# A change to a kernel

A Trainium2 kernel in Tile. Each change is traced through the code before it is run; then its result is given, and at the end why.

## The inputs

From the reference program:

~~~python
D_MODEL = 1024
BATCH = 1
SEQ = 256
DEPTH = 2
GRID_W = 64
EPS = 1e-6
NA_HEADS = 8
NA_HEAD_DIM = 64
NA_WIN_R = 8
NA_WIN_C = 16
NA_QCOLS = 16
NA_KCOLS = 2 * NA_WIN_C
GLA_HEADS = 4
GLA_DK = 64
GLA_DV = 128
GLA_GATE_RANK = 16
GLA_GATE_TAU = 16.0
GLA_CHUNK = 64
MLA_HEADS = 4
MLA_Q_RANK = 256
MLA_KV_RANK = 256
MLA_NOPE = 128
MLA_ROPE = 64
MLA_V = 128
MLA_QBLOCK = 128
ROPE_THETA = 10000.0
D_FF = 2816
N_BRANCH = 3
NA_W = NA_HEADS * NA_HEAD_DIM
GLA_QK_W = GLA_HEADS * GLA_DK
GLA_V_W = GLA_HEADS * GLA_DV
MLA_QK_HEAD = MLA_NOPE + MLA_ROPE
MLA_V_W = MLA_HEADS * MLA_V
IN_SPLITS = (NA_W, NA_W, NA_W,
             GLA_QK_W, GLA_QK_W, GLA_V_W, GLA_V_W, GLA_GATE_RANK, GLA_GATE_RANK,
             MLA_Q_RANK, MLA_KV_RANK, MLA_ROPE,
             N_BRANCH * D_MODEL)
D_IN = 6752
HEAD_DIM = 64
D_MIX = D_MODEL
FOX_HEADS = D_MIX // (4 * HEAD_DIM)
FOX_WIDTH = FOX_HEADS * HEAD_DIM
CONV_CH = D_MIX // 4
CONV_TAPS = 31
NSA_HEADS = D_MIX // (2 * HEAD_DIM)
def setup_inputs(seed=0):
    out = dict(first_inputs(seed))
    for name, value in second_inputs(seed + 1).items():
        if name != "x":
            out[name + "_2"] = value
    return out
def setup_inputs(seed=0):
    import zlib
    import numpy as np
    out = dict(_drawn_inputs(seed))
    spreads = {}
    factors = {'na_q_norm': 7.321,
     'na_k_norm': 7.357,
     'na_rpb': 3.915,
     'gla_gf_bias': 3.577,
     'gla_gb_bias': 3.606,
     'mla_cq_norm': 8.0,
     'mla_ckv_norm': 8.0,
     'mla_q_norm': 8.0,
     'mla_k_norm': 8.0,
     'norm_g_2': 6.583,
     'conv_b_2': 6.529,
     'conv_ln_g_2': 8.0,
     'conv_ln_b_2': 8.0,
     'cmp_pe_k_2': 8.0,
     'cmp_pe_v_2': 4.428,
     'final_g_2': 7.493,
     'gla_gb_up': 2.815}
    for name, (base, spread) in spreads.items():
        noise = np.random.default_rng([zlib.crc32(name.encode()), seed]).standard_normal(out[name].shape)
        drawn = base * np.exp(spread * noise) if base else spread * noise
        out[name] = jnp.asarray(drawn.astype(out[name].dtype))
    for name, factor in factors.items():
        out[name] = (out[name] * factor).astype(out[name].dtype)
    return out
~~~

## The kernel

This version passes the check below. Parts that the changes do not touch are left out, as marked.

~~~python
from contextlib import ExitStack
import numpy as np
import concourse.bass as bass
import concourse.tile as tile
from concourse import mybir
from concourse.masks import make_identity
F32 = mybir.dt.float32
F32R = mybir.dt.float32r
BF16 = mybir.dt.bfloat16
U32 = mybir.dt.uint32
AF = mybir.ActivationFunctionType
OP = mybir.AluOpType
AX = mybir.AxisListType
P = 128
T = 256
D = 1024
KD = 8
FF = 2816
NF = 22
W2CUT = ((0, 7), (7, 7), (14, 8))
# ... lines 21 to 27 stand in the diff
        self.at, self.parts, self.n = {}, [], 0
    def add(self, name, a):
        a = np.asarray(a, np.float32).reshape(P, -1)
        self.at[name] = (self.n, self.n + a.shape[1])
        self.parts.append(a)
        self.n += a.shape[1]
# ... lines 34 to 94 left out
def lay(I):
    I = {k: np.asarray(v) for k, v in I.items()}
    A = {}
    A["x"] = I["x"][0].T.reshape(KD, P, T).transpose(1, 0, 2)
    f13, f2 = [], []
    for l in range(2):
        for f in ("ffn1", "ffn2"):
            w = np.stack([I[f + "_w1"][l].reshape(KD, P, NF, P), I[f + "_w3"][l].reshape(KD, P, NF, P)])
            f13.append(w.transpose(3, 0, 2, 1, 4).reshape(2 * NF, P, KD * P))
            w = I[f + "_w2"][l].reshape(NF, P, KD, P)
            f2.append(w.transpose(2, 1, 0, 3).reshape(KD, P, FF))
    A["f13"], A["f2"] = np.stack(f13), np.stack(f2)
    def aform(w, per):
        n = w.shape[1]
        return w.reshape(KD // per, per, P, n).transpose(0, 2, 1, 3).reshape(KD // per, P, per * n)
# ... lines 110 to 115 left out
    for l in range(2):
# ... lines 117 to 127 left out
        mG.append(bform(col(12), 1).reshape(3, KD, P, 1024))
# ... lines 129 to 195 left out
def fl(a):
    n = len(a.shape)
    return a if n == 2 else a.rearrange("p a b -> p (a b)" if n == 3 else "p a b c -> p (a b c)")
def cut(a, n):
    return a.rearrange("p (n d) -> p n d", n=n)
def wide(a, n):
    return a.unsqueeze(2).broadcast_to([a.shape[0], a.shape[1], n])
def over(a, n):
    return a.unsqueeze(1).broadcast_to([a.shape[0], n, a.shape[1]])
def tok(tb):
    return slice(tb * P, (tb + 1) * P)
class Kernel:
    LOOK = 2
    def __init__(s, es, tc, i, names, dump=None):
        s.tc, s.nc, s.i, s.names, s.dump = tc, tc.nc, i, names, dump or (lambda *a: None)
        s.V, s.A, s.G, s.T = tc.nc.vector, tc.nc.scalar, tc.nc.gpsimd, tc.nc.tensor
        s.cp = es.enter_context(tc.tile_pool(name="cp", bufs=1))
        s.wp = es.enter_context(tc.tile_pool(name="wp", bufs=2))
# ... lines 214 to 220 stand in the diff
        return s.kp.tile(shape, dt, tag=tag, name=tag, bufs=bufs)
    def K2(s, name, shape, dt=F32):
        return s.kp.tile(shape, dt, tag="k2", name=name, bufs=12)
    def B4(s, name, shape, dt=F32):
        return s.kp.tile(shape, dt, tag="b4", name=name, bufs=13)
    def M2(s, name, shape, dt=F32):
# ... lines 227 to 233 left out
    def stream(s, slabs):
        s.slabs, s.loaded, s.ready, s.pos = slabs, [], [], 0
# ... lines 236 to 248 left out
    def convert(s, n=1):
# ... lines 250 to 264 left out
        if n > 1:
            s.todo += [lambda f=f, p=p: f(*p) for p in parts for f in (high, low)]
        else:
            s.todo += [lambda f=f: [f(*p) for p in parts] for f in (high, low)]
        s.ready.append((H, L))
    def flush(s):
        while s.todo:
            s.todo.pop(0)()
    def start(s, g, load):
# ... lines 274 to 281 left out
        for k in range(KD):
            s.xn(k, g())
            if k in (0, 3):
                s.todo.pop(0)()
                s.todo.pop(0)()
        s.convert(2)
        s.flush()
    def take(s, ahead=True):
        s.flush()
        r = s.ready.pop(0)
# ... lines 292 to 297 left out
    def spawn(s, gen, delay=2):
        t = [s.now + delay, gen]
        s.tasks.append(t)
        return t
    def tick(s):
        s.now += 1
        if s.todo:
            s.todo.pop(0)()
        for t in list(s.tasks):
            if t[0] <= s.now and t in s.tasks:
                s.step(t)
    def step(s, t):
        d = next(t[1], None)
        if d is None:
            s.tasks.remove(t)
        else:
            t[0] = s.now + d
    def begin(s, gen):
# ... lines 316 to 321 stand in the diff
        while s.busy(ts):
            s.tick()
    def mm3(s, out, lh, ll, rh, rl, start, stop):
        s.T.matmul(out, lh, rh, start=start, stop=False)
        s.T.matmul(out, lh, rl, start=False, stop=False)
        s.T.matmul(out, ll, rh, start=False, stop=stop)
# ... lines 328 to 330 left out
    def rs(s, out, ss, n):
        s.G.tensor_scalar(out, ss, 1.0 / n, EPS, OP.mult, OP.add)
        s.G.tensor_tensor(out, out, s.mhalf[:, : out.shape[-1]], OP.pow)
# ... lines 334 to 342 left out
    def xss(s, k):
        if k == 0:
            s.ss = s.W("ss", [P, T], bufs=1)
            s.G.tensor_tensor(s.ss, s.xT[:, k], s.xT[:, k], OP.mult)
        else:
            q = s.W("sq256", [P, T])
            s.G.tensor_tensor(q, s.xT[:, k], s.xT[:, k], OP.mult)
            s.G.tensor_tensor(s.ss, s.ss, q, OP.add)
    def stats(s, delay=3):
        ss = s.ss
        m, rb = s.m, s.rb = s.W("m", [P, 2]), s.W("rb", [P, T])
        def run():
            p = s.S()
            for tb in range(2):
                s.T.matmul(p[:, tb:tb + 1], ss[:, tok(tb)], s.ones[:, :1], start=True, stop=True)
            yield 1
# ... lines 359 to 364 stand in the diff
                s.V.tensor_scalar(dg[:, tb], s.ident, m[:, tb:tb + 1], None, OP.mult)
            yield 1
            p = s.S()
            for tb in range(2):
# ... lines 369 to 374 stand in the diff
        ps = [s.D(), s.D()]
        for k0 in range(0, KD, per):
            H, L = s.take()
            for tb in range(2):
                o, t = ps[tb][:, :cols], tok(tb)
                for kk in range(per):
                    k, c = k0 + kk, slice(kk * cols, (kk + 1) * cols)
                    s.T.matmul(o, s.xh[:, k, t], H[:, c], start=(k == 0), stop=False)
                    s.T.matmul(o, s.xh[:, k, t], L[:, c], start=False, stop=False)
# ... lines 384 to 390 stand in the diff
            a = slice((at * nk + k) * P, (at * nk + k + 1) * P)
            s.mm3(out, H[:, a], L[:, a], xh(k), xl(k), k == 0, k == nk - 1)
            if k % 4 == 3:
                s.tick()
    def col2(s, late=False):
        p = s.D()
        if not late:
            for c in range(2):
                s.col(p[:, c * T:(c + 1) * T], KD, lambda k: s.xh[:, k], lambda k: s.xl[:, k])
            return p
        ws = [s.take(), s.take(False)]
        for ks in (range(6), range(6, KD)):
            for c, (H, L) in enumerate(ws):
                for k in ks:
                    a = tok(k)
                    s.mm3(p[:, c * T:(c + 1) * T], H[:, a], L[:, a], s.xh[:, k], s.xl[:, k], c + k == 0, c * k == KD - 1)
# ... lines 407 to 410 left out
    def out_proj(s, scale, nextg, first, wait=lambda: None):
        ps = [s.D(), s.D(), s.D(), s.S()]
        for half in (first, 1 - first):
            if half != first:
                wait()
            for j in range(4):
# ... lines 417 to 424 left out
                if j < 3:
                    x = fl(s.xT[:, 2 * j:2 * j + 2])
# ... lines 427 to 434 left out
    def after(s, f, a, b):
# ... lines 436 to 439 left out
        s.begin(run())
    def ffn(s, nextg, delay=3, late=True):
# ... lines 442 to 444 left out
        def gated(f, p):
            while s.busy([s.stat]):
# ... lines 447 to 454 left out
        for f in range(NF):
            s.begin(gated(f, s.col2(late and f == 0)))
        for m in range(KD):
# ... lines 458 to 467 left out
            s.V.scalar_tensor_tensor(s.xT[:, m], t, 0.5, s.xT[:, m], OP.mult, OP.add)
            nextg(m)
    def na_norm(s, g):
        def ev(ps):
            z, sq = ([s.K2(a, [P, 512]) for _ in range(2)] for a in ("z", "sq"))
# ... lines 473 to 482 stand in the diff
            yield 4
            for tb in range(2):
                s.V.tensor_tensor(cut(z[tb], 8), cut(z[tb], 8), wide(r[:, 8 * tb:8 * tb + 8], 64), OP.mult)
            yield 2
            pt = [s.trans(z[tb], 4) for tb in range(2)]
# ... lines 488 to 490 left out
        return ev
    def na_k(s, l):
# ... lines 493 to 495 left out
            s.A.activation(s.kbd[0:64, :, 0, tok(tb)], pt[0:64], AF.Copy, scale=gk[0:64])
            s.V.tensor_scalar(s.kbd[64:128, :, 1, tok(tb)], pt[64:128], gk[64:128], None, OP.mult)
        return s.group(512, 2, s.na_norm(g))
    def na_q(s, l):
        s.na_qT = s.B4("na_qT", [P, 4, T])
# ... lines 501 to 512 stand in the diff
        s.nc.gpsimd.dma_start(bias.rearrange("p h r c -> p (h r c)"), s.i["rpb"][l, pair])
        for h in range(2):
            s.G.tensor_tensor(bias[:, h], bias[:, h], over(s.c("window"), 6), OP.add)
        return bias
    def heads_t(s, Ps):
# ... lines 518 to 531 left out
        s.A.activation(ts[0][:, :w], pts[0][:, :w], AF.Copy)
        s.V.tensor_copy(ts[1][:, :w], pts[1][:, :w])
        return ts
    def na_pair(s, l, pair, bias, y):
        ps = [s.S(), s.S()]
        for tb in range(2):
# ... lines 538 to 544 stand in the diff
        yield 1
        o = s.S()
        for kb in range(2):
            for h in range(2):
                hd = 2 * pair + h
                s.T.matmul(o[h * 64:(h + 1) * 64, :T], s.na_v[:, kb, hd * 64:(hd + 1) * 64], PT[h][:, kb * T:(kb + 1) * T], start=(kb == 0), stop=(kb == 1))
        yield 2
        s.split(y[0][:, pair], y[1][:, pair], o[:, :T])
    def weights(s, ps, ws, bias, gates=None, act=False):
        sts, es, scs = [], [], []
        for tb in range(2):
# ... lines 556 to 561 left out
        for tb in range(2):
# ... lines 563 to 567 left out
        yield from s.normalise(es, sts, ws, gates, act)
        return es
    def normalise(s, es, sts, ws, gates=None, act=False):
        for tb in range(2):
# ... lines 572 to 576 left out
        for tb in range(2):
# ... lines 578 to 583 left out
    def plain_weights(s, ps):
        es, sts = [], [s.W("st", [P, 4], bufs=8) for _ in range(2)]
        for tb in range(2):
            s.V.tensor_reduce(sts[tb][:, :2], cut(ps[tb], 2), AX.X, OP.max, negate=True)
        yield 1
        for tb in range(2):
# ... lines 590 to 594 left out
        yield from s.normalise(es, sts, (T, T))
        return es
    def mla_c(s, l):
        s.cTh, s.cTl = s.B4("cTh", [P, 4, T], F32R), s.B4("cTl", [P, 4, T], F32R)
        def ev(ps):
            z, sq = ([s.K2(a, [P, 512]) for _ in range(2)] for a in ("z", "sq"))
            ss, r = s.W("ss16", [P, 16]), s.W("r16", [P, 16])
            for tb in range(2):
                s.A.activation(z[tb], ps[tb], AF.Copy, scale=s.m[:, tb:tb + 1])
# ... lines 604 to 609 stand in the diff
                s.V.tensor_tensor(cut(z[tb], 2), cut(z[tb], 2), wide(r[:, 2 * tb:2 * tb + 2], T), OP.mult)
            yield 2
            pt = [s.trans(z[tb], 4) for tb in range(2)]
            yield 2
            for tb in range(2):
                s.split(s.cTh[:, :, tok(tb)], s.cTl[:, :, tok(tb)], cut(pt[tb], 4))
        return s.group(512, 2, ev)
    def misc(s, l):
        p = s.D()
# ... lines 619 to 630 stand in the diff
        s.tab = {}
        for nm in ("k", "q"):
            g = s.p1("m%sr" % nm)
            if nm == "k":
                g2 = s.W("mkr2", [P, 64], bufs=1)
                s.G.tensor_scalar(g2, g, sc, None, OP.mult)
                g = g2
            C, Sn = s.W("tabC" + nm, [P, 2, 64], bufs=1), s.W("tabS" + nm, [P, 2, 64], bufs=1)
            lo, hi = slice(0, 32), slice(32, 64)
            s.G.tensor_tensor(C[:, :, lo], co, over(g[:, lo], 2), OP.mult)
            s.G.tensor_tensor(C[:, :, hi], co, over(g[:, hi], 2), OP.mult)
            s.G.tensor_tensor(Sn[:, :, lo], si, over(g[:, hi], 2), OP.mult)
            s.G.tensor_scalar(Sn[:, :, lo], Sn[:, :, lo], -1.0, None, OP.mult)
            s.G.tensor_tensor(Sn[:, :, hi], si, over(g[:, lo], 2), OP.mult)
            s.tab[nm] = (C, Sn)
        s.mgk = s.W("mgk", [P, 1])
        s.V.tensor_scalar(s.mgk, s.p1("mq"), s.p1("mk"), sc, OP.mult, OP.mult)
    def mla_kr(s, l):
        s.mla_tables(l)
        s.krs, s.kro = s.W("krs", [P, 2]), s.W("kro", [P, 2, 64], bufs=1)
        pk = s.S()
        for tb in range(2):
            s.T.transpose(pk[:, tb * 64:(tb + 1) * 64], s.misc_sb[64:128, tok(tb)], s.ident[64:128, 64:128])
        yield 2
        kr = s.W("kr", [P, 2, 64], bufs=1)
        s.A.activation(fl(kr), pk[:, :P], AF.Copy)
# ... lines 657 to 663 stand in the diff
        s.mla_v = s.B4("mla_v", [P, 2, 512])
        r = []
        def up(ps, n, k0):
            H, L = s.take()
            for tb in range(2):
                for k in range(2):
# ... lines 670 to 674 left out
        def r_ev(pr):
            s.A.activation(fl(zr), pr, AF.Copy)
            yield 2
            s.A.activation(fl(sr), fl(zr), AF.Square)
        def q_ev(tb, pn):
            z, sq = s.K2("z", [P, 4, P]), s.K2("sq", [P, 4, P])
            s.A.activation(fl(z), pn, AF.Copy)
            yield 2
            s.A.activation(sq, z, AF.Square)
            yield 2
            ss, r4 = s.W("ss8", [P, 8], bufs=4), s.W("r4", [P, 4], bufs=4)
            s.V.tensor_reduce(ss[:, :4], sq, AX.X, OP.add)
            s.V.tensor_reduce(ss[:, 4:], cut(sr[:, tb], 4), AX.X, OP.add)
# ... lines 688 to 697 stand in the diff
            yield 2
            s.A.activation(s.qnT[:, :, tok(tb)], cut(pt, 4), AF.Copy)
            s.A.activation(s.qrT[:, :, tok(tb)], cut(pu[:, :T], 2), AF.Copy)
        def k_ev(tb, pn):
            z, sq = s.K2("z", [P, 4, P]), s.K2("sq", [P, 4, P])
            s.A.activation(fl(z), pn, AF.Copy)
# ... lines 704 to 706 left out
            ss, r4 = s.W("ss8", [P, 8], bufs=4), s.W("r4", [P, 4], bufs=4)
            s.V.tensor_reduce(ss[:, :4], sq, AX.X, OP.add)
            s.V.tensor_scalar(ss[:, :4], ss[:, :4], s.krs[:, tb:tb + 1], None, OP.add)
            s.rs(r4, ss[:, :4], 192)
            ro = s.K2("ro", [P, 4, 64])
            s.G.tensor_tensor(ro, s.kro[:, tb:tb + 1].broadcast_to([P, 4, 64]), wide(r4, 64), OP.mult)
            yield 2
            s.V.tensor_tensor(z, z, wide(r4, P), OP.mult)
            yield 2
            pt, pu = s.trans(fl(z), 4), s.trans(fl(ro), 2)
# ... lines 717 to 724 left out
        s.begin(r_ev(pr))
        ps = [s.D(), s.D()]
        up(ps, 512, 0)
        for tb in range(2):
            r.append(s.begin(q_ev(tb, ps[tb])))
        ps = [s.D(), s.D()]
        up(ps, 512, 2)
        for tb in range(2):
            s.V.tensor_copy(s.mla_v[:, tb], ps[tb])
        ps = [s.D(), s.D()]
        up(ps, 512, 2)
        for tb in range(2):
            r.append(s.begin(k_ev(tb, ps[tb])))
        return r
    def mla_pair(s, l, pair, y):
        ps = [s.S(), s.S()]
        for tb in range(2):
            s.T.matmul(ps[tb], s.qrT[:, pair, tok(tb)], fl(s.rbd[:, pair]), start=True, stop=False)
            for h in range(2):
                hd = 2 * pair + h
# ... lines 745 to 751 stand in the diff
        yield 1
        o = s.S()
        for h in range(2):
            for kb in range(2):
                s.T.matmul(o[:, h * T:(h + 1) * T], s.mla_v[:, kb, tok(2 * pair + h)], PT[h][:, kb * T:(kb + 1) * T], start=(kb == 0), stop=(kb == 1))
        yield 2
        a = slice(2 * pair, 2 * pair + 2)
        s.split(fl(y[0][:, a]), fl(y[1][:, a]), o)
    def gla_qk(s, l):
        s.qd, s.kd = s.B4("qd", [P, 2, 4, 2, 64]), s.B4("kd", [P, 2, 4, 2, 64])
        m8 = s.W("m8", [P, 2])
        s.V.tensor_scalar(m8, s.m, 0.125, None, OP.mult)
        def qk(ps):
            for tb in range(2):
# ... lines 766 to 773 stand in the diff
        def r(ps):
# ... lines 775 to 787 stand in the diff
        gf = g.rearrange("p b h r d -> p b (h r d)")
        ps = [s.S(), s.S()]
        for tb in range(2):
            s.T.matmul(ps[tb], s.misc_sb[:, tok(tb)], s.big[:, :512], start=True, stop=True)
        yield 2
        u, a = ([s.K2(n, [P, 512]) for _ in range(2)] for n in ("u", "a"))
        for tb in range(2):
# ... lines 795 to 798 left out
        for tb in range(2):
            s.A.activation(a[tb], a[tb], AF.Exp)
            yield 1
        for tb in range(2):
            s.A.activation(a[tb], a[tb], AF.Ln, bias=s.one)
            yield 2
        for tb in range(2):
            s.V.scalar_tensor_tensor(gf[:, tb], u[tb], 0.0, a[tb], OP.min, OP.subtract)
    def gla(s, l, y, group):
# ... lines 808 to 811 left out
        def decays(tb):
# ... lines 813 to 828 left out
            s.G.tensor_tensor(fr(kend), fr(s.kd), ec, OP.mult)
            pq, pk = s.trans(fr(s.qd), 4), s.trans(fr(s.kd), 4)
            yield 2
            s.V.tensor_tensor(fl(qe[:, tb]), pq, E, OP.mult)
            s.V.tensor_tensor(fl(ke[:, tb]), pk, En, OP.mult)
        d = []
        for tb in range(2):
            d.append(s.begin(decays(tb)))
            yield 4
        while s.busy(d):
            yield 2
        st = [s.B4("gst", [P, 2, 4, P]) for _ in range(2)]
        S = lambda h: st[h // 2][:, h % 2]
        for x in st:
            s.G.memset(x[0:64, :, 0], 0.0)
            s.G.memset(x[64:128, :, 3], 0.0)
        f, b = slice(0, 64), slice(64, 128)
        def states(hp):
            U = [s.S(), s.S()]
            for h in range(2):
                for c in range(4):
                    half, tb, hh = c % 2, c // 2, 2 * hp + h
                    r = (f, b)[half]
                    s.T.matmul(U[half][:, tok(h * 2 + tb)], kend[r, tb, hh].rearrange("p r d -> p (r d)"), s.gv[r, tb, tok(hh)], start=True, stop=True)
# ... lines 853 to 863 left out
        def intra(tb):
# ... lines 865 to 869 left out
            s.V.copy_predicated(s.at[:, tb], over(s.msk[:, :P], 4), cut(pf, 4))
            s.V.copy_predicated(s.at[:, tb], over(s.msk[:, P:], 4), cut(pb, 4))
        d = []
        for x in (states(0), intra(0), states(1), intra(1)):
            d.append(s.begin(x))
            yield 2
        while s.busy(d):
            yield 2
        def result(tb):
            o = s.S()
            for h in range(4):
                s.T.matmul(o[:, tok(h)], s.at[:, tb, h], s.gv[:, tb, tok(h)], start=True, stop=False)
# ... lines 882 to 889 left out
            ss, r4 = s.W("ss8", [P, 8], bufs=4), s.W("r4", [P, 4], bufs=4)
            s.V.tensor_reduce(ss[:, :4], cut(sq, 4), AX.X, OP.add)
            s.rs(r4, ss[:, :4], 128)
            yield 2
            s.V.tensor_tensor(cut(n, 4), cut(t, 4), wide(r4, P), OP.mult)
# ... lines 895 to 898 left out
        for tb in range(2):
            group.append(s.begin(result(tb)))
            yield 2
    def gates(s):
# ... lines 903 to 905 left out
        s.V.tensor_tensor(cut(z, 2), cut(p, 2), over(s.rb, 2), OP.mult)
        s.A.activation(h, z, AF.Tanh, scale=0.5)
        return h
    def branch(s, b, y, tasks):
        for half in range(2):
            gs = [s.gates(), s.gates()]
            s.need(tasks)
            for c2 in range(2):
# ... lines 914 to 922 left out
                if b == 1:
                    s.G.tensor_tensor(mx, mx, t, OP.add)
                else:
                    s.V.tensor_tensor(mx, mx, t, OP.add)
                    a = slice(2 * c2, 2 * c2 + 2)
                    s.begin(s.split_late(fl(s.mh[half][:, a]), fl(s.ml[half][:, a]), mx))
# ... lines 929 to 932 left out
        s.V.tensor_tensor(l, src, h.bitcast(F32), OP.subtract)
    def mix(s, l, nextg):
        s.big = s.W("big", [P, 1024], bufs=1)
        s.nc.gpsimd.dma_start(s.big, s.i["up"][l])
        s.stats()
        tc_ = s.mla_c(l)
# ... lines 939 to 945 stand in the diff
        y_mla, y_na, y_gla = [], [], []
        g_mla, g_na, g_gla = [], [], []
        ready = []
# ... lines 949 to 954 stand in the diff
                yield 4
            while "na" not in ready or s.busy(na):
                yield 2
            y_na.extend(s.Y())
            b = s.na_bias(l, 0)
            for p in range(4):
                g_na.append(s.begin(s.na_pair(l, p, b, y_na)))
# ... lines 962 to 964 left out
            while "g" not in ready or s.busy([t_g]):
# ... lines 966 to 970 left out
        lt = s.spawn(launch())
# ... lines 972 to 974 left out
        ready.append("na")
        s.need([s.gla_vr(l)])
        ready.append("g")
        s.mixed = [s.B4("mixed", [P, 1024]) for _ in range(2)]
        s.branch(0, y_mla, g_mla)
        s.branch(1, y_na, g_na)
        s.mh = [s.B4("mh", [P, 4, T], F32R) for _ in range(2)]
# ... lines 982 to 988 stand in the diff
            s.V.tensor_tensor(cut(z, 2), cut(p, 2), over(s.rb, 2), OP.mult)
# ... lines 990 to 995 stand in the diff
        z, h, a = (s.K2(n, [P, 512]) for n in ("z", "th", "a"))
        s.cwh = s.W("cwh", [P, 62], bufs=1)
        s.G.tensor_scalar(s.cwh, s.p2("cw"), 0.5, None, OP.mult)
        s.V.tensor_tensor(cut(z, 2), cut(pb, 2), over(s.rb, 2), OP.mult)
# ... lines 1000 to 1006 stand in the diff
            y, w = s.ypad[:, c, t:t + T], s.cwh[:, c * 31 + t:c * 31 + t + 1]
            if t == 0:
# ... lines 1009 to 1015 stand in the diff
        for tb in range(2):
            for c in range(2):
                s.T.transpose(pt[:, tok(2 * tb + c)], acc[:, c, tok(tb)], s.ident)
        yield 2
        yn = s.K2("yn", [P, 512])
        mv, r = s.W("mv", [P, 2, 2]), s.W("lnr", [P, 2])
        bs = s.W("bs", [P, 2, s.nc.vector.BN_STATS_DIM])
        ch = lambda a, j: a[:, j * T:(j + 1) * T]
        for tb in range(2):
            s.V.bn_stats(bs[:, tb], ch(pt, tb))
            s.V.bn_aggr(mv[:, tb], bs[:, tb])
        s.G.tensor_scalar(r, mv[:, :, 1], EPS, None, OP.add)
        s.G.tensor_tensor(r, r, s.mhalf[:, :2], OP.pow)
        for tb in range(2):
            s.V.tensor_scalar(ch(yn, tb), ch(pt, tb), mv[:, tb, 0:1], r[:, tb:tb + 1], OP.subtract, OP.mult)
        yield 2
        pt = s.D()
        for tb in range(2):
            for c in range(2):
                s.T.transpose(pt[:, tok(2 * c + tb)], yn[:, tok(2 * tb + c)], s.ident)
        yield 2
        z, h = s.K2("z", [P, 512]), s.K2("th", [P, 512])
        for c in range(2):
            s.A.activation(ch(z, c), ch(pt, c), AF.Identity, scale=s.p2("lg")[:, c:c + 1], bias=s.p2("lb")[:, c:c + 1])
        s.A.activation(h, z, AF.Tanh, scale=0.5)
        yield 2
        s.V.scalar_tensor_tensor(z, h, 1.0, z, OP.add, OP.mult)
        s.cvh, s.cvl = s.K2("cvh", [P, 2, T], F32R), s.K2("cvl", [P, 2, T], F32R)
        s.split(fl(s.cvh), fl(s.cvl), z)
    def conv_out(s, l):
# ... lines 1046 to 1050 left out
        s.V.scalar_tensor_tensor(y, p, 0.25, fl(s.cg), OP.mult, OP.mult)
        s.split(fl(s.mh[0][:, 2:4]), fl(s.ml[0][:, 2:4]), y)
    def rope2(s, x, n, co, si, w=P):
        t, u = s.W("r2t", [P, 8, 16]), s.W("r2u", [P, 8, 16])
        b = lambda a: over(a[:w], n)
        s.G.tensor_tensor(t[:w, :n], x[:, :, 0:16], b(co), OP.mult)
        s.G.tensor_tensor(u[:w, :n, 0:8], x[:, :, 8:16], b(si[:, 0:8]), OP.mult)
        s.G.tensor_tensor(u[:w, :n, 8:16], x[:, :, 0:8], b(si[:, 8:16]), OP.mult)
        s.G.tensor_tensor(x[:, :, 0:16], t[:w, :n], u[:w, :n], OP.add)
    def cs2(s, tb):
        return tuple(s.c(a)[:, tb * 16:(tb + 1) * 16] for a in ("cos2", "sin2"))
    def nsa_k(s, l):
# ... lines 1063 to 1068 stand in the diff
                s.A.activation(fl(k), ps[tb][:, :T], AF.Copy, scale=m)
                s.V.scalar_tensor_tensor(u[:, tb], ps[tb][:, 256:260], m, s.p2("foxb"), OP.mult, OP.add)
# ... lines 1071 to 1076 stand in the diff
            k2 = []
            for tb in range(2):
                k = s.K2("nk2", [P, 4, 2, 64])
                s.V.tensor_copy(k, ks[tb].unsqueeze(2).broadcast_to([P, 4, 2, 64]))
                k2.append(fl(k))
            a = s.W("lfa", [P, 8])
            s.V.scalar_tensor_tensor(a, fl(u), -1.0, fl(u), OP.mult, OP.min)
# ... lines 1084 to 1086 left out
            s.V.scalar_tensor_tensor(fl(s.lf), fl(u), 0.0, a, OP.min, OP.subtract)
# ... lines 1088 to 1093 left out
        return s.group(284, 2, ev)
    def nsa_q(s, l):
        m8 = s.W("m8", [P, 2])
        s.V.tensor_scalar(m8, s.m, 0.125, None, OP.mult)
        s.nqT = s.B4("nqT", [P, 4, T])
        def ev(ps):
            q = [s.K2("nq", [P, 8, 64]) for _ in range(2)]
# ... lines 1101 to 1107 stand in the diff
                s.A.activation(s.nqT[:, :, tok(tb)], cut(pt[tb], 4), AF.Copy)
        return s.group(512, 2, ev)
    def cmp_in(s, l):
        p = s.col2()
        kv = s.K2("z", [P, 2, T])
        b = s.B4("x2", [P, 2, 512])
        s.x2 = [b[:, j] for j in range(2)]
        def run():
            while s.busy([s.stat]):
                yield 2
            s.V.tensor_tensor(kv, cut(p, 2), over(s.rb, 2), OP.mult)
            yield 2
            for j, nm in enumerate("kv"):
                x2 = s.x2[j][:, :480].rearrange("p (g n o) -> p g n o", g=2, n=15)
                s.G.memset(s.x2[j][:, 480:], 0.0)
                pe = cut(s.p2("pe" + nm), 2)
                for g in range(2):
                    r = slice(g * 64, (g + 1) * 64)
                    for h in range(2):
                        s.V.tensor_tensor(x2[h * 64:(h + 1) * 64, g], kv[r, j, 16 * h:16 * h + 240].rearrange("p (n o) -> p n o", n=15), over(pe[r, h], 15), OP.add)
                yield 2
        return s.begin(run())
    def cmp_hidden(s, l):
# ... lines 1131 to 1163 left out
        for c in range(2):
            for g in range(2):
                s.V.tensor_copy(s.hTd[:, c, g, :, 0:15], over(hg[:, c, g], 4))
# ... lines 1167 to 1173 left out
        s.G.tensor_copy(k2[:30], kc[:30].broadcast_to([30, 2, 64]))
        o = s.S()
        for g in range(2):
            for c in range(2):
                s.T.matmul(o[:, g * 64:(g + 1) * 64], fl(s.hTd[:, c, g]), w2[:, c, 64:], start=(c == 0), stop=(c == 1))
        yield 2
        s.vbd = s.M2("vbd", [P, 2, 4, 64])
        for g in range(2):
            s.V.tensor_tensor(s.vbd[:, g], over(o[:, g * 64:(g + 1) * 64], 4), cut(s.big[:, 256:512], 4), OP.mult)
        o = s.S()
        s.T.transpose(o[:, :30], fl(k2[:30]), s.ident[:30, :30])
# ... lines 1185 to 1189 left out
    def cmp_heads(s, tb):
        ps = s.S()
        for pair in range(4):
            s.T.matmul(ps[:, pair * 64:(pair + 1) * 64], s.nqT[:, pair, tok(tb)], s.kcz[:, pair // 2], start=True, stop=True)
        yield 2
        c = lambda nm: over(cut(s.c(nm), 2)[:, tb], 8)
# ... lines 1196 to 1199 left out
        s.G.tensor_tensor(s3, s3, wide(st[:, 0], 32), OP.subtract)
        yield 2
        s.A.activation(sc, sc, AF.Exp)
        s.G.tensor_tensor(s3, s3, c("cmpmul"), OP.mult)
# ... lines 1204 to 1208 left out
        s.V.tensor_tensor(s3, s3, wide(st[:, 1], 32), OP.mult)
# ... lines 1210 to 1213 left out
    def fox_qk(s, l):
        s.fqT = s.M2("fqT", [P, 2, T])
        p = s.col2()
        s.V.scalar_tensor_tensor(s.fqT, cut(p, 2), 0.125, over(s.rb, 2), OP.mult, OP.mult)
        p = cut(s.col2(), 2)
        for h in range(2):
            r = slice(h * 64, (h + 1) * 64)
            s.V.tensor_tensor(s.rbd[r, :, h], p[r], over(s.rb[r], 2), OP.mult)
    def fox_bias(s, l):
# ... lines 1223 to 1229 left out
        s.G.tensor_copy(lb, s.lf.unsqueeze(3).broadcast_to([P, 2, 4, P]))
        yield 4
        cq = s.W("cq", [P, 2, 4])
        s.V.tensor_copy(fl(cq), pq[:, :8])
        for hp in range(2):
            pc = s.S()
            for h in range(2):
                hh, o = 2 * hp + h, h * T
                s.T.matmul(pc[:, o:o + T], lb[:, 0, hh], cum[:, 0], start=True, stop=False)
                s.T.matmul(pc[:, o + P:o + T], lb[:, 1, hh], cum[:, 1, P:T], start=False, stop=True)
            yield 2
            for h in range(2):
                hh, o = 2 * hp + h, h * T
                s.V.scalar_tensor_tensor(s.fb0[:, hh], pc[:, o:o + P], cq[:, 0, hh:hh + 1], s.c("causal")[:, P:T], OP.subtract, OP.add)
                s.V.scalar_tensor_tensor(s.fb1[:, hh], pc[:, o:o + T], cq[:, 1, hh:hh + 1], s.c("causal"), OP.subtract, OP.add)
# ... lines 1245 to 1253 left out
    def fox_pair(s, l, pair):
        ws = (P, T)
        ps = [s.S(), s.S()]
        for tb in range(2):
            s.T.matmul(ps[tb][:, :2 * ws[tb]], s.fqT[:, pair, tok(tb)], s.rbd[:, pair, :, :ws[tb]], start=True, stop=True)
        yield 2
        es = yield from s.weights(ps, ws, lambda tb, h: (s.fb1 if tb else s.fb0)[:, 2 * pair + h], act=True)
        yield 1
        pts = s.causal_t(es)
# ... lines 1263 to 1268 stand in the diff
                hd = 2 * pair + h
                s.T.matmul(y[h * 64:(h + 1) * 64, kb * P:T], s.nv[:, kb, hd * 64:(hd + 1) * 64], ts[h][:, kb * T:kb * P + T], start=(kb == 0), stop=(kb == 1))
        yield 2
        z = s.K2("z", [P, T])
        s.V.scalar_tensor_tensor(z, y[:, :T], 0.5, s.fg[:, pair], OP.mult, OP.mult)
        s.split(s.mh[0][:, pair], s.ml[0][:, pair], z)
    def nsa_pair(s, l, pair, br, kept):
        g, ws = pair // 2, (P, T)
        ps = [s.S(), s.S()]
        for tb in range(2):
            s.T.matmul(ps[tb][:, :2 * ws[tb]], s.nqT[:, pair, tok(tb)], s.kbd[:, 2 * br + g, :, :ws[tb]], start=True, stop=True)
        yield 2
        gates = [cut(s.gs[:, tb], 8)[:, 2 * pair:2 * pair + 2, 1 + br] for tb in range(2)]
        es = yield from s.weights(ps, ws, lambda tb, h: s.c("causal")[:, P - tb * P:], gates, True)
        yield 1
        pts = s.causal_t(es)
        yield 1
        kept[(pair, br)] = s.evac_t(pts, 384, br == 0)
        yield 1
# ... lines 1288 to 1294 stand in the diff
        for b in range(2):
            ts = kept.pop((pair, b))
            for kb in range(2):
                for h in range(2):
                    v = s.nv[:, kb, 256 + b * P + g * 64:256 + b * P + (g + 1) * 64]
                    s.T.matmul(y[h * 64:(h + 1) * 64, kb * P:T], v, ts[h][:, kb * T:kb * P + T], start=False, stop=(b + kb == 2))
        yield 2
        z = s.K2("z", [P, T])
        s.V.scalar_tensor_tensor(z, y[:, :T], 0.5, s.ng[:, pair], OP.mult, OP.mult)
        s.split(s.mh[1][:, pair], s.ml[1][:, pair], z)
    def hybrid(s, l, nextg):
        s.big = s.W("big", [P, 1024], bufs=1)
# ... lines 1307 to 1321 stand in the diff
            b = s.begin(s.fox_bias(l))
            while s.busy([t_q]):
                yield 1
            for br in range(2):
                for pair in range(4):
                    nsa.append(s.begin(s.nsa_pair(l, pair, br, kept)))
                    yield STAGGER
                while "fox" not in ready or s.busy([b]):
                    yield 1
                for pair in range(2 if br == 0 else 0):
                    fox.append(s.begin(s.fox_pair(l, pair)))
                    yield STAGGER
        def compressed():
            while s.busy([t_q, t_c]):
                yield 1
            for tb in range(2):
                s.pc.append(s.begin(s.cmp_heads(tb)))
                yield STAGGER
        lt = s.spawn(launch())
        s.spawn(compressed())
# ... lines 1342 to 1356 stand in the diff
        s.out_proj(1.0, nextg, 0, lambda: s.need(Live(lambda: [lt] + nsa)))
    def final(s, out):
        sq = s.K2("sqf", [P, 2, T])
        s.A.activation(fl(sq), fl(s.xT[:, 6:8]), AF.Square)
        p = s.S()
        parts = (s.ss, sq[:, 0], sq[:, 1])
        for tb in range(2):
            for j, a in enumerate(parts):
                s.T.matmul(p[:, tb:tb + 1], a[:, tok(tb)], s.ones[:, :1], start=(j == 0), stop=(j == 2))
        for k in range(KD):
# ... lines 1367 to 1369 left out
        s.G.tensor_tensor(m, m, s.mhalf[:, :2], OP.pow)
        dg = s.W("dg", [P, 2, P], bufs=1)
        for tb in range(2):
            s.V.tensor_scalar(dg[:, tb], s.ident, m[:, tb:tb + 1], None, OP.mult)
        p = s.S()
        for tb in range(2):
            s.T.matmul(p[:, tok(tb)], s.ones, dg[:, tb], start=True, stop=True)
        for j in range(4):
            a = slice(2 * j, 2 * j + 2)
            o = s.K2("o", [P, 2, T])
            s.V.tensor_tensor(o, s.xT[:, a], over(p[:, :T], 2), OP.mult)
# ... lines 1381 to 1386 left out
def setup(s):
    nc, i = s.nc, s.i
    s.xT = s.C("xT", [P, KD, T])
    s.xh, s.xl = s.C("xh", [P, KD, T], F32R), s.C("xl", [P, KD, T], F32R)
    s.ident = s.C("ident", [P, P])
    make_identity(nc, s.ident)
    s.ones = s.C("ones", [P, P])
    nc.gpsimd.memset(s.ones, 1.0)
    s.one = s.ones[:, :1]
    s.mhalf = s.C("mhalf", [P, 16])
    nc.gpsimd.memset(s.mhalf, -0.5)
    s.A.activation(s.W("ms", [P, 2]), s.mhalf[:, :2], AF.Copy)
def setup_late(s):
    nc, i = s.nc, s.i
    cst = s.C("cst", [P, i["cst"].shape[1]])
    s.c = lambda n: cst[:, s.names["_cst"][n][0]:s.names["_cst"][n][1]]
    s.msk = s.C("msk", [P, 2 * P], U32)
    s.kbd = s.C("kbd", [P, 4, 2, T])
    s.rbd = s.C("rbd", [P, 2, 2, T])
    s.zero = s.C("zero", [P, 1084])
    s.at = s.zero[:, :1024].rearrange("p (b h t) -> p b h t", b=2, h=4)
    s.kcz = s.C("kcz", [P, 2, 64])
# ... lines 1409 to 1417 left out
def emit(tc, i, out, names, dump=None, stop=None, first=True):
    with ExitStack() as es:
# ... lines 1420 to 1430 left out
        add = lambda src, cols, gain=None: slabs.append((src, cols, gain))
        def ffn_slabs(j):
            for f in range(2 * NF):
                add(i["f13"][j, f], 1024)
            for m in range(KD):
                for k, n in W2CUT:
                    add(i["f2"][j, m][:, k * P:(k + n) * P], n * P)
        for l in range(2 if first else 0):
            ffn_slabs(2 * l)
            group = lambda g: [add(i["mA"][l, g, h], 1024) for h in range(4)]
            gain = lambda n, l=l: (lambda: [col(0, l, n)[:, k:k + 1] for k in range(2)])
            group(0)
            add(i["mM"][l], 1024)
            group(3)
# ... lines 1445 to 1448 left out
            for g in (1, 4, 2, 5, 6):
                group(g)
            for b in range(3):
                G = lambda h: [add(i["mG"][l, (2, 0, 1)[b], 4 * h + j], 1024) for j in range(4)]
                for h in range(2):
                    G(h)
# ... lines 1455 to 1483 left out
        if first:
            next(late)
            s.spawn(late, 8)
# ... lines 1487 to 1520 left out
OUT = (P, KD, T)
def final(r):
    return r.transpose(1, 0, 2).reshape(D, T).T.reshape(1, T, D)
def kernel(**inputs):
    import concourse.bacc as bacc
    from concourse.bass_utils import run_bass_kernel_spmd
# ... lines 1527 to 1537 left out
~~~

## The check

Each version is built for the chip and then run in the instruction-level simulator with its race detector on. The run must end, and the outputs must be finite and agree with the reference within bounds. A version can fail by a data race, a semaphore race, a deadlock, NaN or inf, wrong values, a read of memory that it has not written, or a refusal by the build. The simulator fills memory that was never written with NaN and refuses most reads of bytes that still belong to an earlier tile. Tile gives a tile its slot at its first write; tiles of one tag take their slots in the order in which the code first writes them, while other ready work may be reordered; a deadlock over slots is found when the kernel is built.

## Change 1, to the kernel above

~~~diff
--- before.py
+++ after.py
@@ -21,7 +21,6 @@
 EPS = 1e-6
 NEG = -1e30
 BIG = 3e38
-CONV = 2
 STAGGER = 3
 class Pack:
     def __init__(self):
@@ -214,7 +213,7 @@
         s.kp = es.enter_context(tc.tile_pool(name="kp", bufs=2))
         s.pd = es.enter_context(tc.tile_pool(name="pd", bufs=3, space=bass.MemoryType.PSUM))
         s.pa = es.enter_context(tc.tile_pool(name="pa", bufs=5, space=bass.MemoryType.PSUM))
-        s.tasks, s.now, s.todo = [], 0, []
+        s.tasks, s.now, s.todo, s.there = [], 0, [], set()
     def C(s, name, shape, dt=F32):
         return s.cp.tile(shape, dt, tag=name, name=name)
     def W(s, tag, shape, dt=F32, bufs=2):
@@ -316,6 +315,9 @@
         t = s.spawn(gen)
         s.step(t)
         return t
+    def until(s, *names):
+        while not s.there.issuperset(names):
+            yield 1
     def busy(s, ts):
         return any(t in s.tasks for t in ts)
     def need(s, ts):
@@ -359,6 +361,7 @@
             ms = s.W("ms", [P, 2])
             s.V.tensor_scalar(ms, p[:, :2], 1.0 / D, EPS, OP.mult, OP.add)
             s.G.tensor_tensor(m, ms, s.mhalf[:, :2], OP.pow)
+            s.there.add("m")
             yield 1
             dg = s.W("dg", [P, 2, P], bufs=1)
             for tb in range(2):
@@ -369,6 +372,7 @@
                 s.T.matmul(p[:, tok(tb)], s.ones, dg[:, tb], start=True, stop=True)
             yield 1
             s.A.activation(rb, p[:, :T], AF.Copy)
+        s.there.discard("m")
         s.stat = s.spawn(run(), delay)
         return s.stat
     def group(s, cols, per, evac):
@@ -384,7 +388,9 @@
                     s.T.matmul(o, s.xl[:, k, t], H[:, c], start=False, stop=(k == KD - 1))
                 if cols > 300 or tb:
                     s.tick()
-        return s.begin(evac(ps))
+                if k == KD - 1 and not tb:
+                    ev = s.begin(evac(ps))
+        return ev
     def col(s, out, nk, xh, xl, slab=None, at=0):
         H, L = slab or s.take()
         for k in range(nk):
@@ -473,10 +479,10 @@
             ss, r = s.W("ss16", [P, 16]), s.W("r16", [P, 16])
             for tb in range(2):
                 s.A.activation(z[tb], ps[tb], AF.Copy, scale=s.m[:, tb:tb + 1])
-            yield 2
+                yield 1
             for tb in range(2):
                 s.A.activation(sq[tb], z[tb], AF.Square)
-            yield 2
+                yield 1
             for tb in range(2):
                 s.V.tensor_reduce(ss[:, 8 * tb:8 * tb + 8], cut(sq[tb], 8), AX.X, OP.add)
             s.rs(r, ss, 64)
@@ -501,12 +507,12 @@
         def g(tb, pt):
             s.A.activation(s.na_qT[:, :, tok(tb)], pt, AF.Copy)
         return s.group(512, 2, s.na_norm(g))
-    def scaled(s, dst):
+    def scaled(s, dst, name):
         def ev(ps):
             for tb in range(2):
                 s.A.activation(dst[:, tb], ps[tb], AF.Copy, scale=s.m[:, tb:tb + 1])
-            return
-            yield
+                yield 1
+            s.there.add(name)
         return ev
     def na_bias(s, l, pair):
         bias = s.W("nab", [P, 768]).rearrange("p (h r c) -> p h r c", h=2, r=6)
@@ -538,7 +544,7 @@
             s.T.matmul(ps[tb], s.na_qT[:, pair, tok(tb)], fl(s.kbd[:, pair]), start=True, stop=True)
         yield 2
         Ps = yield from s.weights(ps, (T, T), lambda tb, h: fl(bias[:, h, 2 - 2 * tb:6 - 2 * tb]))
-        yield 1
+        yield 2
         pts = s.heads_t(Ps)
         yield 1
         PT = s.evac_t(pts)
@@ -604,6 +610,7 @@
                 for j in range(2):
                     a = slice(j * T, (j + 1) * T)
                     s.A.activation(sq[tb][:, a], z[tb][:, a], AF.Square, accum_out=ss[:, 2 * tb + j:2 * tb + j + 1])
+                yield 1
             s.rs(r[:, :4], ss[:, :4], T)
             yield 2
             for tb in range(2):
@@ -619,12 +626,12 @@
         s.col(p[:, :T], KD, lambda k: s.xh[:, k], lambda k: s.xl[:, k])
         s.misc_sb = s.W("misc", [P, T], bufs=1)
         s.V.tensor_tensor(s.misc_sb, p[:, :T], s.rb, OP.mult)
-    def rope(s, out, x, n, C, Sn, tb):
+    def rope(s, e, out, x, n, C, Sn, tb):
         t, u = s.K2("rot", [P, 4, 64]), s.K2("rot2", [P, 4, 64])
-        s.G.tensor_tensor(t[:, :n], x, over(C[:, tb], n), OP.mult)
-        s.G.tensor_tensor(u[:, :n, 0:32], x[:, :, 32:64], over(Sn[:, tb, 0:32], n), OP.mult)
-        s.G.tensor_tensor(u[:, :n, 32:64], x[:, :, 0:32], over(Sn[:, tb, 32:64], n), OP.mult)
-        s.G.tensor_tensor(out, t[:, :n], u[:, :n], OP.add)
+        e.tensor_tensor(t[:, :n], x, over(C[:, tb], n), OP.mult)
+        e.tensor_tensor(u[:, :n, 0:32], x[:, :, 32:64], over(Sn[:, tb, 0:32], n), OP.mult)
+        e.tensor_tensor(u[:, :n, 32:64], x[:, :, 0:32], over(Sn[:, tb, 32:64], n), OP.mult)
+        e.tensor_tensor(out, t[:, :n], u[:, :n], OP.add)
     def mla_tables(s, l):
         co, si = cut(s.c("cos1"), 2), cut(s.c("sin1"), 2)
         sc = 192.0 ** -0.5
@@ -657,7 +664,7 @@
         for tb in range(2):
             sr = s.K2("sr", [P, 64])
             s.A.activation(sr, kr[:, tb], AF.Square, accum_out=s.krs[:, tb:tb + 1])
-            s.rope(s.kro[:, tb:tb + 1], kr[:, tb:tb + 1], 1, *s.tab["k"], tb)
+            s.rope(s.G, s.kro[:, tb:tb + 1], kr[:, tb:tb + 1], 1, *s.tab["k"], tb)
     def mla_up(s, l):
         s.qnT, s.knT = s.B4("qnT", [P, 4, T]), s.B4("knT", [P, 4, T])
         s.qrT = s.M2("qrT", [P, 2, T])
@@ -688,10 +695,10 @@
             s.V.tensor_tensor(ss[:, :4], ss[:, :4], ss[:, 4:], OP.add)
             s.rs(r4, ss[:, :4], 192)
             z4 = cut(zr[:, tb], 4)
-            s.G.tensor_tensor(z4, z4, wide(r4, 64), OP.mult)
+            yield 2
+            s.V.tensor_tensor(z4, z4, wide(r4, 64), OP.mult)
             ro = z4
-            s.rope(ro, z4, 4, *s.tab["q"], tb)
-            yield 2
+            s.rope(s.V, ro, z4, 4, *s.tab["q"], tb)
             s.V.tensor_tensor(z, z, wide(r4, P), OP.mult)
             yield 2
             pt, pu = s.trans(fl(z), 4), s.trans(fl(ro), 2)
@@ -745,7 +752,7 @@
                 s.T.matmul(ps[tb][:, h * T:(h + 1) * T], s.qnT[:, hd, tok(tb)], s.knT[:, hd], start=False, stop=(h == 1))
         yield 2
         Ps = yield from s.plain_weights(ps)
-        yield 1
+        yield 2
         pts = s.heads_t(Ps)
         yield 1
         PT = s.evac_t(pts)
@@ -766,8 +773,7 @@
                 q = ps[tb].rearrange("p (a h d) -> p a h d", a=2, h=4).unsqueeze(3).broadcast_to([P, 2, 4, 2, 64])
                 s.A.activation(s.qd[:, tb], q[:, 0], AF.Copy, scale=m8[:, tb:tb + 1])
                 s.V.tensor_scalar(s.kd[:, tb], q[:, 1], s.m[:, tb:tb + 1], None, OP.mult)
-            return
-            yield
+                yield 1
         s.group(512, 2, qk)
     def gla_vr(s, l):
         s.gv, s.sg = s.B4("gv", [P, 2, 512]), s.B4("sg", [P, 2, 512])
@@ -775,13 +781,13 @@
             z, h = ([s.K2(a, [P, 512]) for _ in range(2)] for a in ("z", "th"))
             for tb in range(2):
                 s.A.activation(z[tb], ps[tb], AF.Copy, scale=s.m[:, tb:tb + 1])
-            yield 2
+                yield 1
             for tb in range(2):
                 s.A.activation(h[tb], z[tb], AF.Tanh, scale=0.5)
             yield 2
             for tb in range(2):
                 s.V.scalar_tensor_tensor(s.sg[:, tb], h[tb], 1.0, z[tb], OP.add, OP.mult)
-        s.group(512, 2, s.scaled(s.gv))
+        s.group(512, 2, s.scaled(s.gv, "gv"))
         return s.group(512, 2, r)
     def gla_decay(s, l):
         g = s.gdec = s.B4("g", [P, 2, 4, 2, 64])
@@ -939,7 +945,7 @@
         s.misc(l)
         tk = s.spawn(s.mla_kr(l))
         s.na_v = s.B4("na_v", [P, 2, 512])
-        s.group(512, 2, s.scaled(s.na_v))
+        s.group(512, 2, s.scaled(s.na_v, "na_v"))
         s.need([tc_, tk])
         up = s.mla_up(l)
         t_g = s.spawn(s.gla_decay(l), 4)
@@ -949,6 +955,7 @@
         def launch():
             while s.busy(up):
                 yield 2
+            yield 2
             y_mla.extend(s.Y())
             for p in range(2):
                 g_mla.append(s.begin(s.mla_pair(l, p, y_mla)))
@@ -982,7 +989,7 @@
         s.ml = [s.B4("ml", [P, 4, T], F32R) for _ in range(2)]
         s.branch(2, y_gla, Live(lambda: [lt] + g_gla))
         s.out_proj(0.5, nextg, 0)
-    def silu2(s, out):
+    def silu2(s, out, name):
         p = s.col2()
         z, h = s.K2("z", [P, 512]), s.K2("th", [P, 512])
         def run():
@@ -990,6 +997,8 @@
             s.A.activation(h, z, AF.Tanh, scale=0.5)
             yield 2
             s.V.scalar_tensor_tensor(out, h, 1.0, z, OP.add, OP.mult)
+            s.there.add(name)
+        s.there.discard(name)
         return s.begin(run())
     def glu(s, l):
         pa, pb = s.col2(), s.col2()
@@ -1000,7 +1009,7 @@
         s.A.activation(h, z, AF.Tanh, scale=0.5)
         s.V.tensor_tensor(cut(a, 2), cut(pa, 2), over(s.rb, 2), OP.mult)
         s.V.scalar_tensor_tensor(s.ypad[:, :, 30:], cut(h, 2), 1.0, cut(a, 2), OP.add, OP.mult)
-    def conv(s, l):
+    def conv(s, l, nsa):
         acc = cut(s.W("nab", [P, 768])[:, :512], 2)
         for j in range(62):
             t, c = j // 2, j % 2
@@ -1009,7 +1018,7 @@
                 s.V.tensor_scalar(acc[:, c], y, w, s.p2("cb")[:, c:c + 1], OP.mult, OP.add)
             else:
                 s.V.scalar_tensor_tensor(acc[:, c], y, w, acc[:, c], OP.mult, OP.add)
-            if j % CONV == CONV - 1:
+            if j % 2 or not nsa:
                 yield 1
         yield 2
         pt = s.D()
@@ -1063,6 +1072,7 @@
         s.lf, s.gs, u = s.W("lf", [P, 2, 4]), s.W("gs", [P, 2, 24]), s.W("fu", [P, 2, 4])
         def ev(ps):
             ks = []
+            yield from s.until("m")
             for tb in range(2):
                 m = s.m[:, tb:tb + 1]
                 k = s.K2("nk", [P, 4, 64])
@@ -1071,6 +1081,7 @@
                 s.V.tensor_scalar(s.gs[:, tb], ps[tb][:, 260:284], m, None, OP.mult)
                 s.rope2(k, 4, *s.cs2(tb))
                 ks.append(k)
+                yield 1
             s.A.activation(fl(s.gs), fl(s.gs), AF.Tanh, scale=0.5)
             s.V.tensor_scalar(fl(s.gs), fl(s.gs), 0.5, 0.5, OP.mult, OP.add)
             yield 2
@@ -1101,7 +1112,8 @@
             for tb in range(2):
                 s.A.activation(fl(q[tb]), ps[tb], AF.Copy, scale=m8[:, tb:tb + 1])
                 s.rope2(q[tb], 8, *s.cs2(tb))
-            yield 4
+                yield 1
+            yield 2
             pt = [s.trans(fl(q[tb]), 4) for tb in range(2)]
             yield 2
             for tb in range(2):
@@ -1263,6 +1275,7 @@
         yield 1
         ts = s.evac_t(pts, 384)
         yield 1
+        yield from s.until("nv", "fg")
         y = s.S()
         for kb in range(2):
             for h in range(2):
@@ -1288,7 +1301,8 @@
         if br == 0:
             return
         while len(s.pc) < 2 or s.busy(s.pc):
-            yield 2
+            yield 1
+        yield from s.until("nv", "ng%d" % (pair // 2))
         y = s.S()
         a = (pair % 2) * P
         s.T.matmul(y[:, :T], s.vbd[:, g].rearrange("p h d -> p (h d)")[:, a:a + P], s.pcT[:, g], start=True, stop=False)
@@ -1307,15 +1321,16 @@
         s.nc.gpsimd.dma_start(s.big, s.i["w2"][l])
         s.stats()
         t_k = s.nsa_k(l)
+        s.pc, nsa, fox, ready, kept = [], [], [], [], {}
+        s.there -= {"fg", "cg", "ng0", "ng1", "nv"}
         s.glu(l)
-        tv = s.spawn(s.conv(l))
+        tv = s.spawn(s.conv(l, nsa))
         ti = s.cmp_in(l)
         s.need([ti])
         t_c = s.begin(s.cmp_hidden(l))
         t_q = s.nsa_q(l)
         s.mh = [s.B4("mh", [P, 4, T], F32R) for _ in range(2)]
         s.ml = [s.B4("ml", [P, 4, T], F32R) for _ in range(2)]
-        s.pc, nsa, fox, ready, kept = [], [], [], [], {}
         def launch():
             while s.busy([t_k]):
                 yield 1
@@ -1342,15 +1357,15 @@
         s.fox_qk(l)
         ready.append("fox")
         s.fg, s.cg = s.M2("fg", [P, 2, T]), s.M2("cg", [P, 2, T])
-        s.silu2(fl(s.fg))
+        s.silu2(fl(s.fg), "fg")
         s.nv = s.B4("nv", [P, 2, 512])
-        s.group(512, 2, s.scaled(s.nv))
+        s.group(512, 2, s.scaled(s.nv, "nv"))
         s.ng = s.B4("ng", [P, 4, T])
-        tc_ = s.silu2(fl(s.cg))
-        s.silu2(fl(s.ng[:, 0:2]))
+        tc_ = s.silu2(fl(s.cg), "cg")
+        s.silu2(fl(s.ng[:, 0:2]), "ng0")
         s.need([tv, tc_])
         s.conv_out(l)
-        s.silu2(fl(s.ng[:, 2:4]))
+        s.silu2(fl(s.ng[:, 2:4]), "ng1")
         while len(fox) < 2 or s.busy(fox):
             s.tick()
         s.dump("oc", l, s.mh[1], s.ml[1])
~~~

### Trace

1. The diff, hunk by hunk.
- `CONV` goes; `s.there = set()` and `until` arrive. Both are Python build state.
- `stats` discards "m", then adds it after the pow that writes `m`.
- `group` begins the evacuation after the `tb == 0` half of the last slab. It touches two `pd` tiles, `ps[0]` and `ps[1]`.
- `na_norm`, `scaled`, `mla_c`, `gla_qk`, `gla_vr`, `nsa_k` and `nsa_q` gain a `yield 1` per `tb`.
- `na_pair` and `mla_pair` wait 2 instead of 1; `launch` in `mix` waits 2 more.
- `rope` takes an engine; `q_ev` moves its scaling and rotation to the vector engine (K2 tiles `rot`, `rot2`).
- `silu2` and `scaled` publish names; `fox_pair` and `nsa_pair` wait on "nv", "fg", "ng0", "ng1".
- `conv` gets the `nsa` list and yields after each tap while it is empty; the lists are made before `glu`.

2. `group`, 512 columns, `per` 2. Slabs start at k0 = 0, 2, 4, 6. After the inner loop k is 1, 3, 5, 7, so `if k == KD - 1 and not tb` holds only for k0 = 6, tb = 0. There `ps[0]` has had its stop matmul, `stop=(k == KD - 1)`, and the 7th tick has passed. `ps[1]` still lacks k = 6 and 7. Does any first segment read `ps[1]`? That would give a partial sum.
- `scaled`: reads `ps[0]`, then `yield 1`.
- `na_norm`: writes `z[0]` from `ps[0]`, then yields.
- `mla_c`: line 603 and the `for j` block share the `for tb` body, and the new `yield 1` is at the depth of `for j`. So z[0] and sq[0] come first, then the yield.
- `gla_qk`: `qd[:, 0]`, `kd[:, 0]`, yield. `gla_vr`'s `r`: `z[0]`, yield. `nsa_q`: `q[0]`, rope2, yield.
- `nsa_k`: until, `ps[0]`, yield.
None reads `ps[1]` first.

3. Timing of the second segment. `begin` spawns at now + 2, but `step` resets `t[0] = s.now + d` with d = 1. Next come the tb = 1 matmuls for k = 6 and 7, then `if cols > 300 or tb: s.tick()`. That tick steps the task, so the read of `ps[1]` is emitted after its stop matmul. `ev` is bound on every path, because k reaches 7. The two halves are [P, 512] fp32, one 2 KiB bank each, so ScalarE on `ps[0]` while TensorE writes `ps[1]` meets different banks; the Trainium skill's PSUM page limits collisions to the same bank and quadrant. This closes.

4. Is `s.m` written before the earlier reads? `stats` has delay 3: its matmul is emitted at tick 3, `m` at tick 4, `dg` at 5, the broadcast matmul at 6, `rb` at 7.
- In `mix`, `mla_c` begins after tick 7: `m` was emitted at 4.
- In `hybrid`, `nsa_k` has 284 columns and ticks only for tb = 1. Its begin falls after tick 3, before `m`. `yield from s.until("m")` finds the name absent, since `s.there.discard("m")` ran in `stats`, and yields 1. On tick 4 the stat task, earlier in the list, writes `m` and adds "m"; the evacuation then resumes with tb = 0. tb = 1 follows at tick 5, the first tick of `glu`'s first `col`.
The `pd` pool has 3 slots. `pa` takes the third, `pb` needs `ps[0]`'s; both reads are emitted before `pb`'s first matmul. `glu` reads `rb` after 4 + 8 ticks, beyond 7. `m8` in `nsa_q` and `gla_qk` is computed later still. Covered.

5. `scaled` used to finish inside `begin`; now `dst[:, 1]` is emitted on the last tick of the group. Could a task earlier in the list read `nv` in that tick or before?
- `fox_pair` stops at `until("nv", "fg")`. "nv" is added one tick after the tb = 1 copy, so both halves are written.
- `nsa_pair` stops at `until("nv", "ng%d" % (pair // 2))` before the value matmuls. Pairs 0 and 1 use `ng[:, 0:2]` ("ng0"), 2 and 3 use `ng[:, 2:4]` ("ng1"). The names match.
- `gv` is read in `gla` by `states` and `result`. `launch` waits for "g" in `ready`, added after `need([s.gla_vr(l)])`, a whole group later.
- `na_v` is read by `na_pair`, which waits for "na" in `ready`, again groups later.
- `qd` and `kd` are read in `decays` behind "g".

6. Stale names in layer 1: `s.there -= {"fg", "cg", "ng0", "ng1", "nv"}` runs before any layer-1 pair is launched, and layer 0's pairs end under the `need` passed to `out_proj`. "gv" and "na_v" stay set, but no printed line waits on them. Closed.

7. Can a wait never end? `need([tv, tc_])` ticks before `silu2(..., "ng1")`. `tv` is `conv`, with no named wait; `tc_` is the "cg" silu. Neither needs ng1. Next, `silu2(..., "ng1")` is begun, then fox is awaited; its names "nv" and "fg" come from tasks already begun. The final `need` on `nsa` finds "ng1" started. `launch` waits on `ready`, `t_k`, `t_q` and `b`, none of which hang on "nv", "fg", "ng0" or "ng1"; `t_k` hangs on "m", which the stat task adds. No cycle in the Python tasks.

8. `conv`: with `nsa` empty, every j yields; after the first `nsa.append`, only odd j does. First trip j = 0 writes `acc[:, 0]`, j = 1 writes `acc[:, 1]`, both with t = 0; j = 2 accumulates; j = 61 is t = 30, c = 1. The order of taps is unchanged and `nsa` is the same list object that `launch` appends to, since it is created before `s.spawn(s.conv(l, nsa))`. The task may last about 45 ticks rather than 31; `need([tv, tc_])` precedes `conv_out`, so `cvh` and `cvl` exist. Its `s.D()` tiles are read by its own later segments, with no dependence on a later main-line `D`.

9. `rope` on the vector engine. Operands: `z4` view of `zr`, `C`, `Sn`, `rot`, `rot2`, all from `kp` (SBUF) unless `zr`, made in the left-out lines 717 to 724, differs; it was a GpSimd operand before, and GpSimd cannot touch PSUM, so it is SBUF. All start at partition 0, so the quadrant warning on two-input vector instructions does not apply. In place: `t` and `u` read all of x before `out` is written, and each dependence is tracked. r4 comes from `s.rs` on GpSimd, emitted 2 ticks earlier. `z` is scaled after; `pt, pu` are 2 ticks on. Total yields in `q_ev` are equal (2 + 2 before, 2 + 2 after). K2 order moves only in that `rot` and `rot2` come two ticks later. Both printed callers pass the engine first.

10. Slot order under tag b4 (13) and k2 (12). `launch` in `mix` delays `s.Y()` by 2 ticks, and the per-`tb` yields keep the order z[0], z[1], sq[0], sq[1] in `na_norm`. In `mla_c` it was already z[0], sq[0], z[1], sq[1]. The pairs wait longer before `y = s.S()`, but at that point they hold only the evacuated `ts`, not a PSUM tile of scores. A shifted interleaving of first writes could in principle make a slot cycle; the tags of `evac_t`, `Y` and `heads_t` are in left-out lines, so the total cannot be formed. By tick count, the br = 1 pairs are launched about 20 ticks after `t_q`, and reach `until` some 10 later, close to when "ng1" is issued, so `kept` tiles are not held much longer than before.

11. Does `branch(0, y_mla, g_mla)` see filled lists? `launch` starts 2 ticks later, while `gla_vr` alone gives 16 ticks after "na" is ready. The lists are filled well before.

12. Weighing: no read moves ahead of its writer in the printed lines. The riskiest access is the early evacuation of `ps[1]` and of `s.m` in `nsa_k`; the per-`tb` `yield 1` followed by the tb = 1 `s.tick()` closes the first, `until("m")` the second. The residue is a slot deadlock from shifted interleaving, possible but not indicated. The forecast is a pass.

Verdict before the run: it passes the check (chance of passing: 82 in 100).

### Result

The version passed the check.

## Why change 1 passed

A near version read memory that it had not written, or went out of bounds:

~~~text
RuntimeError: Attempt to read data for sbuf tensor ng_16266 (id: 2298) accessed memory that's potentially conflicting with
  - ml_12198 (line 224, 
~~~

From that version to this one (the hunks that bear on the fault; 7 others are left out):

~~~diff
--- before.py
+++ after.py
@@ -214,5 +214,5 @@
         s.pd = es.enter_context(tc.tile_pool(name="pd", bufs=3, space=bass.MemoryType.PSUM))
         s.pa = es.enter_context(tc.tile_pool(name="pa", bufs=5, space=bass.MemoryType.PSUM))
-        s.tasks, s.now, s.todo = [], 0, []
+        s.tasks, s.now, s.todo, s.there = [], 0, [], set()
     def C(s, name, shape, dt=F32):
         return s.cp.tile(shape, dt, tag=name, name=name)
@@ -316,4 +316,7 @@
         s.step(t)
         return t
+    def until(s, *names):
+        while not s.there.issuperset(names):
+            yield 1
     def busy(s, ts):
         return any(t in s.tasks for t in ts)
@@ -986,5 +990,5 @@
         s.branch(2, y_gla, Live(lambda: [lt] + g_gla))
         s.out_proj(0.5, nextg, 0)
-    def silu2(s, out):
+    def silu2(s, out, name):
         p = s.col2()
         z, h = s.K2("z", [P, 512]), s.K2("th", [P, 512])
@@ -994,4 +998,6 @@
             yield 2
             s.V.scalar_tensor_tensor(out, h, 1.0, z, OP.add, OP.mult)
+            s.there.add(name)
+        s.there.discard(name)
         return s.begin(run())
     def glu(s, l):
@@ -1296,5 +1302,6 @@
             return
         while len(s.pc) < 2 or s.busy(s.pc):
-            yield 2
+            yield 1
+        yield from s.until("nv", "ng%d" % (pair // 2))
         y = s.S()
         a = (pair % 2) * P
@@ -1316,4 +1323,5 @@
         t_k = s.nsa_k(l)
         s.pc, nsa, fox, ready, kept = [], [], [], [], {}
+        s.there -= {"fg", "cg", "ng0", "ng1", "nv"}
         s.glu(l)
         tv = s.spawn(s.conv(l, nsa))
@@ -1350,13 +1358,13 @@
         ready.append("fox")
         s.fg, s.cg = s.M2("fg", [P, 2, T]), s.M2("cg", [P, 2, T])
-        s.silu2(fl(s.fg))
+        s.silu2(fl(s.fg), "fg")
         s.nv = s.B4("nv", [P, 2, 512])
-        s.group(512, 2, s.scaled(s.nv))
+        s.group(512, 2, s.scaled(s.nv, "nv"))
         s.ng = s.B4("ng", [P, 4, T])
-        tc_ = s.silu2(fl(s.cg))
-        s.silu2(fl(s.ng[:, 0:2]))
+        tc_ = s.silu2(fl(s.cg), "cg")
+        s.silu2(fl(s.ng[:, 0:2]), "ng0")
         s.need([tv, tc_])
         s.conv_out(l)
-        s.silu2(fl(s.ng[:, 2:4]))
+        s.silu2(fl(s.ng[:, 2:4]), "ng1")
         while len(fox) < 2 or s.busy(fox):
             s.tick()
~~~

The place most easily broken is the read of `s.ng[:, pair]` near the end of `nsa_pair`. The tile is filled by two `silu2` tasks, `"ng0"` for pairs 0 and 1 and `"ng1"` for pairs 2 and 3, while the pairs run as separate tasks. The second `silu2` is called only after `s.need([tv, tc_])` and `conv_out`, and the longer `conv` moves that point later.

The rule comes from the stated check: a tile gets its slot at its first write, and most reads of bytes still belonging to an earlier tile are refused. A read emitted before its writer has no writer to depend on.

The near version had no wait there except for `s.pc`. Its message names a read of `ng_16266` against `ml_12198`. Both come from `B4`, tag `b4`, so the bytes still counted as `ml`'s when `ng` was read. Which half was read is not in the message; likely `ng[:, 2:4]`, issued last.

Here `yield from s.until("nv", "ng%d" % (pair // 2))` holds the pair until `s.there.add(name)`, which follows the write to `out`. `s.there -= {"fg", "cg", "ng0", "ng1", "nv"}` stops layer 0's names from letting layer 1 pass. In the kernel before the change, no printed wait guarded this read; only tick timing did.

On a chip. No chip run of this version is shown, and a pass in the simulator leaves that open.

The trace in hindsight. The forecast was right. Step 5 decided it: it matched `until("nv", "ng%d" % (pair // 2))` to the two halves of `ng`, and step 6 covered the layer reset. The 31 ticks that step 8 gives the old `conv` task count its taps alone: the five `yield 2` after them bring it to 41. The recounted figures hold: `m` at tick 4 and `rb` at 7, `nsa_k` beginning after tick 3, 4 + 8 ticks before `glu` reads `rb`. Step 12 named other accesses as riskiest, although the near run failed on `ng`. The "about 45 ticks" of step 8 and the slot timing of step 10 were estimates, step 10 resting partly on left-out lines. The pass settles the doubt about a slot deadlock while building.

To carry over. When a change shifts the tick timing of generator tasks that share tiles, check that each read of a tile is emitted after its write, by a wait for the writer's task or for a name published after its write, per half and reset per layer, instead of relying on the old tick counts.
